# A change to a kernel

A Trainium2 kernel in raw Bass. Each change is traced through the code before it is run; then its result is given, and at the end why.

## The inputs

From the reference program:

~~~python
D_MODEL = 1024
BATCH = 1
SEQ = 256
DEPTH = 1
D_MIX = D_MODEL
HG_WIDTH = D_MIX // 2
HG_DK = 128
HG_DV = 128
HG_HEADS = HG_WIDTH // HG_DV
HG_CHUNK = 64
NSA_WIDTH = D_MIX - HG_WIDTH
NSA_DH = 64
NSA_HEADS = NSA_WIDTH // NSA_DH
NSA_KV_HEADS = 2
NSA_GROUP = NSA_HEADS // NSA_KV_HEADS
CMP_LEN = 32
CMP_STRIDE = 16
SLC_LEN = 64
SLC_TOPK = 16
WIN = 512
Q_BLOCK = 128
PLE_DIM = 256
PEER_HEADS = 8
PEER_NKEYS = 128
PEER_N = PEER_NKEYS * PEER_NKEYS
PEER_DKEY = 256
PEER_TOPK = 16
PEER_TOKEN_BLOCK = 128
EPS = 1e-6
KV_WIDTH = NSA_KV_HEADS * NSA_DH
SPLIT_SIZES = (HG_WIDTH, HG_WIDTH, HG_WIDTH, HG_WIDTH, NSA_WIDTH,
               KV_WIDTH, KV_WIDTH, KV_WIDTH, KV_WIDTH, KV_WIDTH, KV_WIDTH, 3 * NSA_HEADS)
SPLIT_POINTS = tuple(int(v) for v in np.cumsum(SPLIT_SIZES)[:-1])
D_IN = int(sum(SPLIT_SIZES))
DEPTH_2 = 2
SB_HEADS = 8
SB_HEAD_DIM = 64
SB_WIDTH = SB_HEADS * SB_HEAD_DIM
RET_HEADS = 4
RET_HEAD_DIM = 128
RET_WIDTH = RET_HEADS * RET_HEAD_DIM
def setup_inputs(seed=0):
    out = dict(first_inputs(seed))
    for name, value in second_inputs(seed + 1).items():
        if name != "x":
            out[name + "_2"] = value
    return out
def setup_inputs(seed=0):
    import zlib
    import numpy as np
    out = dict(_drawn_inputs(seed))
    spreads = {}
    factors = {'hg_lb_logits': 4.315,
     'hg_out_norm': 3.004,
     'nsa_q_norm': 2.741,
     'nsa_k_norm': 2.976,
     'ple_gate_norm': 8.0,
     'sb_q_gain_2': 8.0,
     'sb_k_gain_2': 8.0,
     'ret_out_gain_2': 7.243,
     'gla_b_alpha_2': 3.708,
     'gla_out_gain_2': 7.808,
     'ffn_norm_g_2': 3.412,
     'ffn_conv_b_2': 8.0}
    for name, (base, spread) in spreads.items():
        noise = np.random.default_rng([zlib.crc32(name.encode()), seed]).standard_normal(out[name].shape)
        drawn = base * np.exp(spread * noise) if base else spread * noise
        out[name] = __import__('jax').numpy.asarray(drawn.astype(out[name].dtype))
    for name, factor in factors.items():
        out[name] = (out[name] * factor).astype(out[name].dtype)
    return out
~~~

## The kernel

This version passes the check below. Parts that the changes do not touch are left out, as marked.

~~~python
from contextlib import ExitStack
import numpy as np
import concourse.bass as bass
from concourse import mybir
F32 = mybir.dt.float32
U32 = mybir.dt.uint32
F32R = mybir.dt.float32r
I32 = mybir.dt.int32
ALU = mybir.AluOpType
ACT = mybir.ActivationFunctionType
X = mybir.AxisListType.X
P = 128
T, D = 256, 1024
TT, KD = T // P, D // P
EPS = 1e-6
# ... lines 16 to 22 stand in the diff
CMP_LEN, CMP_STRIDE = 32, 16
NCMP = (T - CMP_LEN) // CMP_STRIDE + 1
PH, NK, TOPK = 8, 128, 16
PAIRS = PH * TOPK
# ... lines 27 to 44 left out
FCH = FT // 2
FHALF = 2048
FUNITS = 3 * FCH
HQ, HF, HI, HGT, NQ, NKC, NVC, NKS, NVS, NKW, NVW, NGATE, D_IN1 = (
    0, 512, 1024, 1536, 2048, 2560, 2688, 2816, 2944, 3072, 3200, 3328, 3352)
RING = 3
G_MIX, G_LB, FIRST_ROWS = 0, 8, 16
G_OUT1, G_PLE, G_MIX2, G_FFN2, G_OUT2, G_OUT3 = 16, 24, (32, 40), (48, 56), 64, 72
# ... lines 53 to 55 left out
C_COLS = {}
# ... lines 57 to 65 left out
def shape_constants():
    c = np.zeros((P, C_WIDTH), np.float32)
    def put(name, a):
        lo, hi = C_COLS[name]
# ... lines 70 to 105 left out
CHUNK_AT = {}
# ... lines 107 to 109 left out
def bank_plan():
    used, plan, turn = [0, 0], [], 0
    for name, c in CHUNKS:
        if name.startswith("down") or name in ("w_out", "peer_wq"):
            plan.append((OWN, tuple(used)))
        elif name == "ple_proj":
# ... lines 116 to 119 left out
            used[turn] += 1
            turn = 1 - turn
    return plan
PLAN = bank_plan()
# ... lines 124 to 134 stand in the diff
                home[len(units)] = places[name][at]
                units.append((CHUNK_AT[name] + n, half))
                at += 1
# ... lines 138 to 143 stand in the diff
ROOTS = ["mix1", "nsa_qk", "hg", "kc", "nsa_o0", "peer0", "nsa_o1", "peer1", "ple", "mix2a", "sbqk", "ret", "ffn2a", "mix2b", "gla", "ffn2b"]
TURNS = ["mix1", "ple", "mix2a", "out2", "ffn2a", "mix2b", "out3", "ffn2b"]
TILE_TURNS = [("out1", 0), ("peer", 0), ("out1", 1), ("peer", 1)]
TILE_BANK = {("out1", 0): 2, ("peer", 0): 2, ("out1", 1): 0, ("peer", 1): 2}
TURN_GAIN = {"mix1": G_MIX, "out1": G_OUT1, "peer": None, "ple": G_PLE, "mix2a": G_MIX2[0], "out2": G_OUT2,
             "ffn2a": G_FFN2[0], "mix2b": G_MIX2[1], "out3": G_OUT3, "ffn2b": G_FFN2[1]}
BY_CHUNK = {"mix2a": None, "ffn2a": "even_w_out", "ffn2b": "odd_w_out"}
NORMS = ["mix1", "peer0", "peer1", "ple", "mix2a", "ffn2a", "mix2b", "ffn2b"]
N_ROW_DMAS = 24
def two_blocks(nc, a, consts, out):
    with ExitStack() as ctx:
        def sb(name, shape, dt=F32):
            return ctx.enter_context(nc.sbuf_tensor(name, shape, dt))
        def sem(name):
            return ctx.enter_context(nc.semaphore(name))
        h = sb("h", [P, TT, D])
        with ExitStack() as rounded:
            m_lo, m_hi = (rounded.enter_context(nc.sbuf_tensor(n_, [P, KD, T], F32R)) for n_ in ("m_lo", "m_hi"))
# ... lines 162 to 172 stand in the diff
                ("mixed", [P, TT, D]),
                ("proj", [P, 7168]),
                ("arena", [P, 8, 1024]),
                ("k2tok", [P, TT, HH * DK]),
                ("state", [P, 3, HH * GLA_DV]),
                ("wX", [P, 4096])))
        w_hi = [sb(f"w_hi{j}", [P, FHALF], F32R) for j in range(2)]
        w_lo = [sb(f"w_lo{j}", [P, FHALF], F32R) for j in range(2)]
# ... lines 181 to 185 left out
            lo_ring = rounded.enter_context(nc.sbuf_tensor("lo_ring", [P, RING, 4096], F32R))
# ... lines 187 to 191 left out
        gcol = sb("gcol", [P, 96])
# ... lines 193 to 215 left out
        ps = ctx.enter_context(nc.psum_tensor("ps", [P, 8, 512], F32))
        psf = ps[:].rearrange("p b n -> p (b n)")
# ... lines 218 to 222 left out
        def grid(ap, b, c):
            return ap.rearrange("p (b c) -> p b c", b=b, c=c)
        def tokens(lo, n, tt=None):
# ... lines 226 to 230 left out
        vblock = state[0:NH * NCMP, 0, 512:1024].rearrange("p (h d) -> p h d", h=NH)
        pc = state[:, 1, 512:512 + TT * NH * NCMP].rearrange("p (t n) -> p t n", t=TT)
        pcT = state[0:NH * NCMP, 2, 512:512 + TT * P].rearrange("p (t n) -> p t n", t=TT)
        p_raw, pT = grid(proj[:, 6144:6656], TT, T), grid(proj[:, 6656:7168], 2, T)
        rows = mixed[:].rearrange("p a n -> p (a n)")
        g_rows, cw_rows, pe_rows = rows[:, 0:P], grid(rows[:, P:3 * P], 2, P), grid(rows[:, 3 * P:5 * P], 2, P)
        first_rows = rows[0:FIRST_ROWS, 5 * P:6 * P]
        w1 = wX[:].rearrange("p (k l m) -> p k l m", k=2, l=CMP_LEN)
        keys_raw, keysT = grid(wX[:, 0:2048], 16, P), grid(wX[:, 2048:4096], 16, P)
        ple = grid(wX[:, 0:2048], TT, D)
        xT_rows = xT[:].rearrange("p (t a) n -> p t (a n)", t=TT)
        v_slots = [mixed[:, 0, :], mixed[:, 1, :], xT_rows[:, 0, :], xT_rows[:, 1, :],
# ... lines 243 to 249 stand in the diff
            "gain_in", "ident_in", "consts_in", "first_in", "rows_blank", "rows_in", "w1_in", "small_in", "keys_in", "p_in"))
        x_in = [sem(f"x_in{tt}") for tt in range(TT)]
        chunk_loaded = [sem(f"chunk_loaded{i}") for i in range(RING)]
        chunk_done = sem("chunk_done")
        pair_read = [sem("pair_read0"), sem("pair_read1")]
        cols_turned, cols_ready = sem("cols_turned"), sem("cols_ready")
        h_ready, ss_ready, var_ready, std_ready = map(sem, ("h_ready", "ss_ready", "var_ready", "std_ready"))
        tile_src, tile_turned, xT_low, xT_high = map(sem, ("tile_src", "tile_turned", "xT_low", "xT_high"))
        wo_done, res_added, q_done, q_read = map(sem, ("wo_done", "res_added", "q_done", "q_read"))
        src_ready, src1_ready, turn_done, xT_dve, xT_act, rstd_ready = map(sem, (
            "src_ready", "src1_ready", "turn_done", "xT_dve", "xT_act", "rstd_ready"))
        dve_chain, act_chain = map(sem, ("dve_chain", "act_chain"))
        lb_in, lb_exp = sem("lb_in"), sem("lb_exp")
        sig_ready = sem("sig_ready")
        cl_forget, cl_log, cl_diff, cl_exp, cl_ready = map(sem, ("cl_forget", "cl_log", "cl_diff", "cl_exp", "cl_ready"))
        cl_a_done, cl_a_ready, cl_k2_turned, cl_k2_ready = map(sem, (
            "cl_a_done", "cl_a_ready", "cl_k2_turned", "cl_k2_ready"))
        cl_add_done, cl_state_ready, cl_o_done, cl_o_read = map(sem, (
            "cl_add_done", "cl_state_ready", "cl_o_done", "cl_o_read"))
        qk_ready, qk_turned, qk_read = map(sem, ("qk_ready", "qk_turned", "qk_read"))
        blk_ready, hid_done, hid_ready, kvc_done, kvc_ready = map(sem, (
            "blk_ready", "hid_done", "hid_ready", "kvc_done", "kvc_ready"))
        kcd_ready, kc_turned, kcT_ready, vb_done, vb_ready = map(sem, (
            "kcd_ready", "kc_turned", "kcT_ready", "vb_done", "vb_ready"))
        cs_done, cs_shift, cs_exp, pc_ready, pc_turned, pcT_ready, oc_done = map(sem, (
            "cs_done", "cs_shift", "cs_exp", "pc_ready", "pc_turned", "pcT_ready", "oc_done"))
        s_done, s_shift, s_exp, p_turned, pT_ready, pv_done, o_read = map(sem, (
            "s_done", "s_shift", "s_exp", "p_turned", "pT_ready", "pv_done", "o_read"))
        keys_turned, keysT_ready, sk_done, sk_read, ple_turned, pleT_ready = map(sem, (
            "keys_turned", "keysT_ready", "sk_done", "sk_read", "ple_turned", "pleT_ready"))
        best_exp, idx_ready, dots_done, gelu_done, weights_ready = map(sem, (
            "best_exp", "idx_ready", "dots_done", "gelu_done", "weights_ready"))
        u_landed, v_landed = ([sem(f"{side}_landed{i}") for i in range(GATHER_SLOTS)] for side in "uv")
        u_used, v_pe_used, v_dve_used, diag_ready, token_ready = map(sem, (
            "u_used", "v_pe_used", "v_dve_used", "diag_ready", "token_ready"))
        sb_z, sb_l, sb_sp, sb_suf, sb_t, sb_w, sb_wm, sb_o, ret_s, ret_d, ret_o = map(sem, (
# ... lines 286 to 292 stand in the diff
        weights = {}
        for name in ("w_in", "w_out", "peer_wq", "ple_gate_w", "even_w_in", "even_w_out", "odd_w_in", "odd_w_out"):
            src = a[name if name in a else name + "_2"]
            weights[name] = src[0].rearrange("(k p) n -> p k n", p=P)
# ... lines 297 to 299 left out
        def unit_scores(u):
            return proj[:, 2048 + 512 * u:2048 + 512 * (u + 1)]
        def token_tile(tt):
            return psf[:, 512 * TOKEN_BANK[tt]:512 * TOKEN_BANK[tt] + D]
# ... lines 304 to 307 left out
        def product_slot(i):
            name, c = CHUNKS[i]
            n = chunk_width(name, c)
            return slot(i)[:, 0:KD * n].rearrange("p (k n) -> p k n", k=KD)
        def mix_weights(j):
            i, half = MIX_UNITS[j]
            name, c = CHUNKS[i]
            n = chunk_width(name, c)
            if MIX_HOME[j][0] == "key":
                place_ = (slice(0, KD), slice(0, n))
            elif by_features_chunk(i):
                place_ = (slice(0, KD), slice(half * n // 2, (half + 1) * n // 2))
            else:
                place_ = (slice(half * KD // 2, (half + 1) * KD // 2), slice(0, n))
            w, lo = (t[:, i % RING, 0:KD * n].rearrange("p (k n) -> p k n", k=KD)[:, place_[0], place_[1]] for t in (ring, lo_ring))
            kind, at = MIX_HOME[j]
            if kind == "proj":
# ... lines 325 to 331 stand in the diff
        def by_features_chunk(i):
            return CHUNK_AT["odd_w_in"] <= i < CHUNK_AT["odd_w_in"] + 3
        def mix_free(j):
            i, half = MIX_UNITS[j]
            if half == 0 and MIX_HOME[j][0] != "key":
                return mix_done, sum(1 for i_, half_ in MIX_UNITS[:j + 1] if half_ == 0 and MIX_HOME[MIX_AT[i_, 0]][0] != "key")
            return chunk_done, i + 1
        def unit_weights(j):
            layer, k = j // FUNITS, j % FUNITS
            if k < 2 * FCH:
                i, lo = CHUNK_AT[f"up{layer}"] + k // 2, FHALF * (k % 2)
# ... lines 343 to 362 left out
        def _(sp):
            for tt in range(TT):
                sp.dma_start(h[:, tt, :], a["x"][0, tt * P:(tt + 1) * P, :]).then_inc(x_in[tt], 16)
            for i, (name, c) in enumerate(CHUNKS):
                if i >= RING:
                    sp.wait_ge(chunk_done, i - RING + 1)
                if name == "ple_proj":
                    dst, src = slot(i)[:, 0:2048].rearrange("p (k n) -> p k n", k=2), a["ple_proj"][0].rearrange("(k p) n -> p k n", p=P)
                    sp.dma_start(dst, src).then_inc(chunk_loaded[i % RING], 16)
                elif name.startswith("up"):
                    dst = slot(i).rearrange("p (u k n) -> p u k n", u=2, k=KD)
                    sp.dma_start(dst, weights[name][:, :, :, 256 * c:256 * c + 256].rearrange("p k u n -> p u k n")).then_inc(chunk_loaded[i % RING], 16)
                elif name.startswith("down"):
                    dst = slot(i)[:, 0:2048].rearrange("p (k n) -> p k n", k=2)
                    sp.dma_start(dst, weights[name][:, 2 * c:2 * c + 2, :]).then_inc(chunk_loaded[i % RING], 16)
                else:
                    n = chunk_width(name, c)
                    sp.dma_start(product_slot(i), weights[name][:, :, 512 * c:512 * c + n]).then_inc(chunk_loaded[i % RING], 16)
# ... lines 381 to 384 left out
        def _(pe):
            mm = nc.tensor.matmul
            def turn(name):
# ... lines 388 to 390 left out
                if name in NORMS:
                    pe.wait_ge(src1_ready, [m for m in NORMS if not m.startswith("peer")].index(name) + 1)
                for b in range(4):
# ... lines 394 to 397 left out
                    last.then_inc(turn_done, 1)
# ... lines 399 to 408 left out
            def tile_ready(name, tt, k):
                if k % 4 == 0:
                    pe.wait_ge((xT_low, xT_high)[k // 4], TILE_TURNS.index((name, tt)) + 1)
# ... lines 412 to 419 left out
            def begin(i):
                turn_, used = PLAN[i]
                pe.wait_ge(chunk_loaded[i % RING], 16 * (i // RING + 1))
# ... lines 423 to 425 left out
            def by_tokens(i, lo, n, col0):
                w = product_slot(i)
                for tt in range(TT):
                    o = psf[:, 1024 * PLAN[i][0] + 512 * tt + col0:][:, 0:n]
# ... lines 430 to 433 left out
            def by_features(i, tiles, m=P):
                w = product_slot(i)
                for j in range(tiles):
                    o = psf[0:m, 1024 * PLAN[i][0] + T * j:][:, 0:T]
                    for k in range(KD):
# ... lines 439 to 445 stand in the diff
                pe.wait_ge(mix_lo, j + 1)
                features, key = by_features_chunk(i), MIX_HOME[j][0] == "key"
                for tile in range(1 if key else 2):
                    for step, (w, x_) in enumerate(((hi, m_hi), (lo, m_hi), (hi, m_lo))):
                        if step not in steps:
                            continue
                        if i == MIX_FIRST[turn_name] and step == 2:
                            pe.wait_ge(m_lo_ready, MIX_TURNS.index(turn_name) + 1)
                        for k in range(lo.shape[1]):
                            if features:
                                x_ready(k)
                                m = min(P, w.shape[2])
                                o = psf[0:m, 1024 * PLAN[i][0] + T * (2 * half + tile):][:, 0:T]
                                last = mm(o, w[:, k, tile * P:tile * P + m], x_[:, k, :], start=(step == k == 0), stop=(step == 2 and k == KD - 1))
                            else:
                                k_ = half * KD // 2 + k
                                x_ready(k_)
# ... lines 463 to 469 stand in the diff
                if i in MIX_FIRST.values() and not by_features_chunk(i):
                    for steps in ((0, 1), (2,)):
                        for half in range(2):
                            split_unit(i, half, steps, steps == (2,))
                else:
                    for half in range(2 if (i, 1) in MIX_AT else 1):
                        split_unit(i, half, (0, 1, 2), True)
            def chunk_products(n, q1, k1, k2):
                pe.wait_ge(cl_ready, n + 1)
                for hd in range(HH):
                    for tt in range(TT):
                        for cc in range(2):
                            at = slice(tt * P + cc * CH, tt * P + cc * CH + CH)
# ... lines 483 to 515 left out
            def head_turns(n, src, count, bank0):
                for j in range(count):
# ... lines 518 to 520 left out
                    if j % 2:
                        last.then_inc(qk_turned, 1)
# ... lines 523 to 528 left out
            for c in range(7):
# ... lines 530 to 541 left out
                last.then_inc(chunk_done, 1)
# ... lines 543 to 553 left out
            for side in (0, 1):
                pe.wait_ge(pair_read[side], PLAN[i0 + 7][1][side])
# ... lines 556 to 589 left out
            pe.wait_ge(qk_read, 4)
            qT, kT = grid(block(2), 4, T), block(6).rearrange("p (a g t) -> p a g t", a=2, g=NG)
            def half(hd):
# ... lines 593 to 646 left out
            def tile_out(tt, steps=()):
                i1 = CHUNK_AT["w_out"]
                at = slice(tt * P, (tt + 1) * P)
                for c in range(2):
                    begin(i1 + c)
                    for k in range(KD):
# ... lines 653 to 655 left out
                        if k == KD - 1:
                            last.then_inc(chunk_done if tt else wo_done, 1)
                        if (c, k) in steps:
                            attention_step(steps[c, k])
            def tile_query(c, tt, bank):
# ... lines 661 to 668 left out
                last.then_inc(chunk_done if tt else q_done, 1)
            def both_queries(c, bank):
# ... lines 671 to 676 left out
                last.then_inc(chunk_done, 1)
# ... lines 678 to 730 left out
            last.then_inc(chunk_done, 1)
# ... lines 732 to 748 left out
            for c in range(2):
                split_product(CHUNK_AT["ple_gate_w"] + c)
            filler(4, 6)
            turn("mix2a")
            i1 = CHUNK_AT["even_w_in"]
# ... lines 754 to 760 stand in the diff
            def sticks(u):
                at = slice(DH * (u % 2), DH * (u % 2) + DH)
                mm(ps[:, 4 + u % 2, 0:T], skT[at, u // 2, 0:P], sqT[at, u // 2, :], start=True, stop=True)
                mm(ps[:, 4 + u % 2, T:T + P], skT[at, u // 2, P:T], sqT[at, u // 2, P:T], start=True, stop=True).then_inc(sb_z, 1)
# ... lines 765 to 784 left out
            def head_step(i):
                if i >= 2:
                    stuck(i - 2)
                if i < NH:
                    suffixes(i)
                if i + 2 < NH:
                    sticks(i + 2)
            free = 1 - PLAN[i1 + 6][0]
            def rope_turns(kind):
                pe.wait_ge(qk_ready, 3 + kind)
                if kind == 0:
                    pe.wait_ge(pair_read[free], PLAN[i1 + 7][1][free])
                else:
                    pe.wait_ge(qk_read, 9)
                for j in range(HH):
                    for tt in range(TT):
# ... lines 801 to 825 stand in the diff
                    if i < 2:
                        pe.wait_ge(qk_read, 10)
                    else:
                        pe.wait_ge(ret_d, i - 1)
                    o = psf[:, 1024 * free + 512 * (i % 2):][:, 0:T + P]
                    mm(o[:, 0:T], rT[:, 4 + i, 0:P], rT[:, i, :], start=True, stop=True)
                    mm(o[:, T:T + P], rT[:, 4 + i, P:T], rT[:, i, P:T], start=True, stop=True).then_inc(ret_s, 1)
                if i >= 1:
# ... lines 834 to 836 left out
                    v_ = [tokens(2560 + u * DK, DK, tt) for tt in range(TT)]
                    mm(ps[:, 4, u * DK:(u + 1) * DK], d_[:, 0:P], v_[0], start=True, stop=True)
                    mm(ps[:, 5, u * DK:(u + 1) * DK], d_[:, P:T], v_[0], start=True, stop=False)
                    mm(ps[:, 5, u * DK:(u + 1) * DK], d_[:, T:T + P], v_[1], start=False, stop=True).then_inc(ret_o, 1)
# ... lines 841 to 847 left out
            def conv_ffn(layer):
# ... lines 849 to 851 left out
                for c in range(FCH):
                    begin(i1 + c)
                    for u in range(2):
                        j = FUNITS * layer + 2 * c + u
                        hi, lo = (w[:].rearrange("p (k n) -> p k n", k=KD) for w in unit_split(j))
# ... lines 857 to 864 left out
                        last.then_inc(unit_done if u == 0 else chunk_done, 1)
                i1 = CHUNK_AT[f"down{layer}"]
                for c in range(FCH):
                    begin(i1 + c)
                    pe.wait_ge(hidden_ready, layer * FCH + c + 1)
                    hi, lo = (w[:].rearrange("p (k n) -> p k n", k=2) for w in unit_split(FUNITS * layer + 2 * FCH + c))
# ... lines 871 to 876 left out
                    last.then_inc(chunk_done, 1)
# ... lines 878 to 883 left out
            adds, outs = [[4, 7], [5, 6], [4, 7]], [[4, 5], [6, 7]]
# ... lines 885 to 913 left out
        def _(act):
# ... lines 915 to 936 left out
            def scaled(name):
                k = ROOTS.index(name)
                act.wait_ge(rstd_ready, k + 1)
                do(hn[:, 1, :], h[:, 1, :], ACT.Copy, scale=rstd[:, k, 1:2]).then_inc(src1_ready, 1)
# ... lines 941 to 944 left out
            def turn(name):
                n, g = TURNS.index(name), TURN_GAIN[name]
                for b in (1, 3):
                    act.wait_ge(turn_done, 4 * n + b + 1)
                    for k in (2 * b, 2 * b + 1):
                        col = G_ONE if g is None else g + k
                        last = do(turned_to(name)[:, k, :], ps[:, 4 + b, (k % 2) * T:(k % 2 + 1) * T], ACT.Copy,
                                  scale=gcol[:, col:col + 1])
                    last.then_inc(xT_act, 1)
            def mix_cast(j, *first):
                i, home = MIX_UNITS[j][0], MIX_HOME[j]
                act.wait_ge(chunk_loaded[i % RING], 16 * (i // RING + 1))
                before = [j_ for j_ in range(j) if MIX_HOME[j_] == home]
                if before:
                    act.wait_ge(*mix_free(before[-1]))
                for wait in first:
                    act.wait_ge(*wait)
                w, _, hi = mix_weights(j)
                if MIX_HOME[j][0] == "proj":
                    w = w.rearrange("p (t k) n -> p t k n", t=TT)
                do(hi, w, ACT.Copy).then_inc(mix_hi, 1)
            def chunk(i):
                act.wait_ge(chunk_done, i + 1)
                return pair(PLAN[i][0]).rearrange("p (t n) -> p t n", t=TT)
            def copy_tokens(i, col, n=512):
                src = chunk(i)
                do(tokens(col, n), src[:, :, 0:n], ACT.Copy).then_inc(pair_read[PLAN[i][0]], 1)
# ... lines 972 to 983 left out
            def keys_to_tokens(n):
                for tt in range(TT):
                    act.wait_ge(cl_k2_turned, 2 * n + tt + 1)
                    do(k2tok[:, tt, :], ps[:, 5 + tt, :], ACT.Copy).then_inc(cl_k2_ready, 1)
            lo, hi = C_COLS["ident"]
            act.dma_start(cst[:, lo:hi], consts[:, lo:hi]).then_inc(ident_in, 16)
            act.dma_start(first_rows[G_MIX:G_MIX + KD, :], a["mix_norm"][0].rearrange("(r c) -> r c", c=P)).then_inc(first_in, 16)
            act.dma_start(first_rows[G_LB:G_LB + 2 * HH, :], a["hg_lb_logits"].rearrange("l (r c) -> (l r) c", c=P)).then_inc(first_in, 16)
            act.dma_start(cst[:, hi:C_WIDTH], consts[:, hi:C_WIDTH]).then_inc(consts_in, 16)
# ... lines 993 to 999 left out
            act.wait_ge(chunk_done, i0 + 1)
            do(block(0), pair(PLAN[i0][0]), ACT.Sigmoid).then_inc(sig_ready, 1)
            act.wait_ge(chunk_done, i0 + 2)
            do(block(1), pair(PLAN[i0 + 1][0]), ACT.Sigmoid).then_inc(sig_ready, 1)
# ... lines 1004 to 1013 left out
            do(tokens(NKS, T), src[:, 1, :].rearrange("p (t n) -> p t n", t=TT), ACT.Copy).then_inc(pair_read[PLAN[i0 + 5][0]], 1)
            src = chunk(i0 + 6)
            do(gates[:], src[:, :, T:T + 24], ACT.Sigmoid)
            do(tokens(NKW, T), src[:, :, 0:T], ACT.Copy).then_inc(pair_read[PLAN[i0 + 6][0]], 1)
# ... lines 1018 to 1020 left out
            for b, g in enumerate((G_NQ, G_NQ, G_KS, G_KW)):
                act.wait_ge(qk_turned, b + 1)
                dst = block(2)[:, 512 * b:512 * b + 512] if b < 2 else block(6)[:, 512 * (b - 2):512 * (b - 1)]
                do(dst, ps[:, 4 + b, :], ACT.Copy, scale=gcol[:, g:g + 1]).then_inc(qk_read, 1)
# ... lines 1025 to 1039 left out
            def tile_square(tt, c):
                act.wait_ge(res_added, 2 * tt + c + 1)
                at = slice(512 * c, 512 * c + 512)
# ... lines 1043 to 1045 left out
            def tile_turn(name, tt, halves):
                n, bank, g = TILE_TURNS.index((name, tt)), TILE_BANK[name, tt], TURN_GAIN[name]
                for half_ in halves:
                    act.wait_ge(tile_turned, 2 * n + half_ + 1)
                    for k in range(4 * half_, 4 * half_ + 4):
                        col = G_ONE if g is None else g + k
                        last = do(xT[:, k, tt * P:(tt + 1) * P], ps[:, bank + half_, k % 4 * P:(k % 4 + 1) * P], ACT.Copy,
                                  scale=gcol[:, col:col + 1])
                    last.then_inc((xT_low, xT_high)[half_], 1)
            def weights_copied(u):
                nk = (u // NH + 1) * P
                act.wait_ge(p_turned, u + 1)
                do(block(3)[:, (u % 2) * 512:][:, 0:512].rearrange("p (a n) -> p a n", a=2)[:, :, 0:nk],
                   ps[:, 6 + u % 2, :].rearrange("p (a n) -> p a n", a=2)[:, :, 0:nk], ACT.Copy).then_inc(pT_ready, 1)
            def query(c, src, tiles=slice(0, TT)):
                if tiles == slice(0, 1):
                    act.wait_ge(q_done, c + 1)
                else:
                    act.wait_ge(chunk_done, CHUNK_AT["peer_wq"] + c + 1)
                dst = proj[:, (c % 2) * 1024:(c % 2 + 1) * 1024].rearrange("p (j t n) -> p j t n", j=2 * HPAIR, t=TT)[:, :, tiles, :]
                do(dst, src.rearrange("p (j t n) -> p j t n", j=2 * HPAIR, n=P), ACT.Copy).then_inc(q_read, 1)
            def scores_out(u):
                place_ = SK_ORDER.index(u)
                act.wait_ge(sk_done, place_ + 1)
                do(unit_scores(u), ps[:, 4 + place_ % SCORE_BANKS, :], ACT.Copy).then_inc(sk_read, 1)
            def token_copied(tt):
                act.wait_ge(tile_src, TILE_TURNS.index(("peer", tt)) + 1)
                if tt == 0:
                    act.wait_ge(keysT_ready, 1)
                else:
                    act.wait_ge(pair_read[1], PLAN[CHUNK_AT["ple_proj"] + 1][1][1])
                do(token_tile(tt), hn[:, tt, :], ACT.Copy).then_inc(token_ready, 1)
# ... lines 1078 to 1093 left out
            do(wX[:, 2048:4096], psf[:, 2048:4096], ACT.Copy).then_inc(keysT_ready, 1)
# ... lines 1095 to 1114 left out
            do(pT.rearrange("p k t -> p (k t)"), ps[:, 0, :], ACT.Copy).then_inc(pleT_ready, 1)
            act.wait_ge(chunk_done, CHUNK_AT["ple_proj"] + 1)
            for side in (0, 1):
                do(ple[:, side, :], pair(side), ACT.Copy).then_inc(pair_read[side], 1)
# ... lines 1119 to 1129 left out
            for u in range(UNITS):
                for b in range(UROWS):
# ... lines 1132 to 1139 left out
                    if v_on_pe(u, b):
# ... lines 1141 to 1144 left out
                        do(diags[n % DIAGS], ident, ACT.Copy, scale=gatew[:, u * UROWS + b:u * UROWS + b + 1]).then_inc(diag_ready, 1)
# ... lines 1146 to 1150 left out
            even = MIX_AT[CHUNK_AT["even_w_in"], 0]
            mix_cast(even)
            mix_cast(even + 1)
            for c in range(2):
                act.wait_ge(chunk_done, i1 + c + 1)
                do(proj[:, c * 1024:(c + 1) * 1024], pair(PLAN[i1 + c][0]), ACT.Sigmoid).then_inc(pair_read[PLAN[i1 + c][0]], 1)
                if c == 0:
                    mix_cast(even + 2)
                    mix_cast(even + 3)
            squares("mix2a")
            root("mix2a", TT)
            scaled("mix2a")
# ... lines 1163 to 1176 stand in the diff
                act.wait_ge(qk_turned, 4 + b + 1)
                do(block(b // 2)[:, 512 * (b % 2):512 * (b % 2) + 512], ps[:, 4 + b, :], ACT.Copy,
                   scale=gcol[:, g:g + 1]).then_inc(qk_read, 1)
            W = T + P
            free = 1 - PLAN[i1 + 6][0]
            outs = MIX_AT[CHUNK_AT["even_w_out"], 0]
            chain = 0
            for i in range(NH + 1):
                if i < NH:
# ... lines 1186 to 1192 left out
                    do(e, e, ACT.Exp, scale=-1.0).then_inc(act_chain, 1)
# ... lines 1194 to 1198 left out
                    act.wait_ge(sb_t, u + 1)
                    if u >= 2:
                        act.wait_ge(sb_o, u - 1)
                    do(block(6 + u % 2)[:, W:2 * W], block(4 + u % 2)[:, W:2 * W], ACT.Exp).then_inc(sb_w, 1)
# ... lines 1203 to 1216 stand in the diff
            do(block(5)[:, 0:512], ps[:, 4, :], ACT.Square).then_inc(ret_sq, 1)
            act.wait_ge(ret_gated, 1)
            do(block(5)[:, 512:1024], ps[:, 5, :], ACT.Square).then_inc(ret_sq, 1)
            root("ret", TT * HH)
            turn("out2")
            def conv_ffn(layer):
                name, j = "ffn2" + "ab"[layer], FUNITS * layer
                act.wait_ge(chunk_done, CHUNK_AT[("even_w_out", "odd_w_out")[layer]] + 1)
# ... lines 1225 to 1230 left out
                for c in range(FCH):
# ... lines 1232 to 1237 left out
                    do(g_hi[:, 2 * c:2 * c + 2, :], e, ACT.Copy).then_inc(g_hi_ready, 1)
                for k in range(2 * FCH + 2, FUNITS):
                    cast(j + k)
            def cast(j):
                i, w = unit_weights(j)
                act.wait_ge(chunk_loaded[i % RING], 16 * (i // RING + 1))
# ... lines 1244 to 1246 left out
                do(w_hi[j % 2][:], w, ACT.Copy).then_inc(hi_ready, 1)
# ... lines 1248 to 1258 left out
            act.wait_ge(chunk_done, i1 + 1)
            do(gaT[:], pair(PLAN[i1][0])[0:16, 0:T], ACT.Copy).then_inc(pair_read[PLAN[i1][0]], 1)
            mix_cast(odd + 4)
            act.wait_ge(chunk_done, i1 + 2)
            do(block(0), pair(PLAN[i1 + 1][0]), ACT.Copy, scale=DK ** -0.5).then_inc(pair_read[PLAN[i1 + 1][0]], 1)
# ... lines 1264 to 1269 left out
            do(block(5), block(5), ACT.Exp, scale=-1.0).then_inc(act_chain, 1)
# ... lines 1271 to 1274 left out
            act.wait_ge(chunk_done, i1 + 3)
            do(block(2), pair(PLAN[i1 + 2][0]), ACT.Copy).then_inc(pair_read[PLAN[i1 + 2][0]], 1)
# ... lines 1277 to 1288 left out
            do(tokens(2048, 512), src, ACT.Silu).then_inc(pair_read[PLAN[i1 + 5][0]], 1)
            outs = MIX_AT[CHUNK_AT["odd_w_out"], 0]
# ... lines 1291 to 1297 left out
            do(tokens(2560, 512), src, ACT.Silu).then_inc(pair_read[PLAN[i1 + 6][0]], 1)
# ... lines 1299 to 1304 left out
        def _(dve):
            v = nc.vector
            links = [0]
            def link(ins):
                links[0] += 1
                ins.then_inc(dve_chain, 1)
                dve.wait_ge(dve_chain, links[0])
# ... lines 1312 to 1343 left out
            def tile_residual(tt):
                for c in range(2):
                    if tt == 0:
                        dve.wait_ge(wo_done, c + 1)
                    else:
                        dve.wait_ge(chunk_done, CHUNK_AT["w_out"] + c + 1)
# ... lines 1350 to 1359 left out
            def turn(name):
                n, g = TURNS.index(name), TURN_GAIN[name]
                for b in (0, 2):
                    dve.wait_ge(turn_done, 4 * n + b + 1)
# ... lines 1364 to 1368 left out
            def residual(name, first_unit=None):
                i1 = CHUNK_AT[name]
                for c in range(2):
                    if c and first_unit is not None:
                        split(first_unit)
                        split(first_unit + 1)
                    dve.wait_ge(chunk_done, i1 + c + 1)
                    o = h[:, :, 512 * c:512 * (c + 1)]
                    v.tensor_tensor(o, o, pair(PLAN[i1 + c][0]).rearrange("p (t n) -> p t n", t=TT), ALU.add)\
                        .then_inc(pair_read[PLAN[i1 + c][0]], 1)
            def split(j):
                w = unit_weights(j)[1]
                dve.wait_ge(hi_ready, j + 1)
# ... lines 1382 to 1390 stand in the diff
                dve.wait_ge(xT_dve, 2 * (n + 1))
                dve.wait_ge(xT_act, 2 * (n + 1))
                for k in range(KD):
                    ins = v.scalar_tensor_tensor(m_lo[:, k, :], ps[:, 4 + k // 2, (k % 2) * T:(k % 2 + 1) * T], gcol[:, g + k:g + k + 1],
                                                 m_hi[:, k, :].bitcast(F32), ALU.mult, ALU.subtract)
                ins.then_inc(m_lo_ready, 1)
# ... lines 1397 to 1449 left out
            v.tensor_copy(gcol[:, 0:FIRST_ROWS], ps[:, 0, 0:FIRST_ROWS]).then_inc(cols_ready, 1)
# ... lines 1451 to 1464 left out
            v.scalar_tensor_tensor(block(0), pair(PLAN[i0][0]), DK ** -0.5, block(0), ALU.mult, ALU.mult).then_inc(pair_read[PLAN[i0][0]], 1)
            dve.wait_ge(sig_ready, 2)
            for hd in range(HH):
                f = grid(block(1), HH, T)[:, hd, :]
                ins = v.tensor_scalar(f, f, lbw[:, 5, hd:hd + 1], lbw[:, 0, hd:hd + 1], ALU.mult, ALU.add)
                if hd == 0:
                    ins.then_inc(pair_read[PLAN[i0 + 1][0]], 1)
# ... lines 1472 to 1478 left out
            v.tensor_tensor(gate, src, gate, ALU.mult).then_inc(pair_read[PLAN[i0 + 3][0]], 1)
# ... lines 1480 to 1644 left out
            def best_keys(u, hd):
                dve.wait_ge(sk_read, SK_ORDER.index(u) + 1)
# ... lines 1647 to 1701 left out
            def expert_sum(tt):
# ... lines 1703 to 1706 left out
                v.tensor_tensor(h[:, tt, :], h[:, tt, :], psf[:, 2048 + D * tt:2048 + D * (tt + 1)], ALU.add).then_inc(h_ready, 1)
# ... lines 1708 to 1781 left out
            for j in (0, 1):
                mix_split(even + j)
            for c in range(2):
                if c:
                    for j in (2, 3):
                        mix_split(even + j)
                dve.wait_ge(*read_out(i1 + c))
                g_ = grid(proj[:, c * 1024:(c + 1) * 1024], TT, 512)
                link(v.tensor_tensor(g_, g_, ple[:, :, 512 * c:512 * (c + 1)], ALU.mult))
                v.tensor_tensor(h[:, :, 512 * c:512 * (c + 1)], h[:, :, 512 * c:512 * (c + 1)], g_, ALU.add).then_inc(h_ready, 1)
            norm("mix2a")
            turn("mix2a")
            mix_low("mix2a")
            for j in (4, 5):
                mix_split(even + j)
            i1 = CHUNK_AT["even_w_in"]
            dve.wait_ge(*read_out(i1))
            dve.wait_ge(*read_out(i1 + 1))
            k = ROOTS.index("sbqk")
            for tt in range(TT):
                ins = v.tensor_tensor(block(4 + tt), tokens(0, 1024, tt), tokens(0, 1024, tt), ALU.mult)
            link(ins)
            link(v.tensor_reduce(std[:, k, 0:32], grid(block(4, 2), 32, DH), X, ALU.add))
# ... lines 1805 to 1809 left out
            def rope(tt, kind):
                dve.wait_ge(*read_out(i1 + 3 + kind))
                shape = (P, HH, 64)
                at = slice(HH * kind * P, HH * (kind + 1) * P)
                x_, o, t_ = (x.rearrange("p (h e d) -> p h e d", h=HH, e=2) for x in (
                    tokens(1536 + 512 * kind, 512, tt), rot[:, tt, at], rot_sin[:, tt, at]))
# ... lines 1816 to 1818 left out
                v.tensor_tensor(o[:, :, 0, :], x_[:, :, 0, :], cos, ALU.mult)
                link(v.tensor_tensor(o[:, :, 1, :], x_[:, :, 1, :], cos, ALU.mult))
                v.tensor_tensor(o[:, :, 0, :], o[:, :, 0, :], t_[:, :, 0, :], ALU.subtract)
# ... lines 1822 to 1827 stand in the diff
            def diagonal(ap):
                return grid(ap, 3, P)[:, 0:3:2, :]
            strict = cview("sbmask").unsqueeze(1).broadcast_to((P, 2, P))
            for i in range(NH + 3):
# ... lines 1832 to 1850 left out
                if i in (3, 4, 6, 7):
                    rope(i % 2 if i > 4 else i - 3, i // 5)
                if i >= 3:
# ... lines 1854 to 1862 stand in the diff
                    dve.wait_ge(ret_o, i - 1)
                dc = grid(cview("decay"), HH, T)[:, i, :]
                s_ = psf[:, 1024 * free + 512 * (i % 2):][:, 0:W]
# ... lines 1866 to 1873 left out
            k = ROOTS.index("ret")
            link(v.tensor_reduce(std[:, k, 0:TT * HH], grid(block(5), TT * HH, DK), X, ALU.add))
            r = rsqrt("ret", std[:, k, 0:TT * HH], TT * HH, width=DK)
            v.tensor_tensor(mixed[:, :, 512:1024].rearrange("p t (h d) -> p t h d", h=HH), block(4).rearrange("p (t h d) -> p t h d", t=TT, h=HH),
# ... lines 1878 to 1884 stand in the diff
                two = slice(2 * c, 2 * c + 2)
                dve.wait_ge(g_hi_ready, layer * FCH + c + 1)
                v.tensor_tensor(g_lo[:, two, :], conv[:, c % 2], g_hi[:, two, :].bitcast(F32), ALU.subtract).then_inc(hidden_ready, 1)
            def conv_ffn(layer):
# ... lines 1889 to 1891 left out
                n, g = TURNS.index(name), TURN_GAIN[name]
                dve.wait_ge(xT_dve, 2 * (n + 1))
                dve.wait_ge(xT_act, 2 * (n + 1))
                for k in range(KD):
                    ins = v.scalar_tensor_tensor(x_lo[:, k, :], ps[:, 4 + k // 2, (k % 2) * T:(k % 2 + 1) * T], gcol[:, g + k:g + k + 1],
# ... lines 1897 to 1899 left out
                for c in range(FCH):
# ... lines 1901 to 1917 left out
                    dve.wait_ge(chunk_done, i1 + c + 1)
                    split(j + 2 * c + 3)
                    dve.wait_ge(conv_silu, layer * FCH + c + 1)
                    v.tensor_tensor(e, e, v_, ALU.mult).then_inc(pair_read[PLAN[i1 + c][0]], 1)
# ... lines 1922 to 1926 left out
                dve.wait_ge(chunk_done, CHUNK_AT[f"down{layer}"] + FCH)
                for tt in range(TT):
                    v.tensor_tensor(h[:, tt, :], h[:, tt, :], psf[:, 2048 + D * tt:2048 + D * (tt + 1)], ALU.add).then_inc(down_read, 1)
# ... lines 1930 to 1953 left out
            outs = MIX_AT[CHUNK_AT["odd_w_out"], 0]
# ... lines 1955 to 1964 left out
            for half_ in range(2):
                dve.wait_ge(*read_out(i1 + 5 + half_))
                at = slice(512 * half_, 512 * half_ + 512)
# ... lines 1968 to 1977 left out
        def _(pool):
# ... lines 1979 to 2014 left out
            pool.wait_ge(tile_src, TILE_TURNS.index(("out1", 1)) + 1)
# ... lines 2016 to 2061 left out
~~~

## The check

Each version is built for the chip and then run in the instruction-level simulator with its race detector on. The run must end, and the outputs must be finite and agree with the reference within bounds. A version can fail by a data race, a semaphore race, a deadlock, NaN or inf, wrong values, a read of memory that it has not written, or a refusal by the build. The simulator fills memory that was never written with NaN and refuses most reads of bytes that still belong to an earlier tile. The race detector takes semaphore waits and drains, with what follows from them, as order. Queue order serves between TensorE's matmuls and transposes, except in the row-tile case below; on another engine it does not order a compute instruction's write after an earlier compute instruction's read, whatever the distance. It also counts as data races, when nothing orders them, two engines on one PSUM bank and 32-partition quadrant, reads included; two matmuls from different row tiles of one tiling mode into one bank and quadrant; and two Pool instructions in which different Q7 cores both read or both write the same 16 partitions, the cores being counted from each operand's start partition. A wait on an engine's compute instruction covers its earlier compute instructions. Most reads of SBUF or PSUM bytes last written under another tensor's name are refused, padding included.

## Change 1, to the kernel above

~~~diff
--- before.py
+++ after.py
@@ -16,7 +16,7 @@
 BIG = 1e30
 CH = 64
 NCH = T // CH
-STICK_EVERY = 6
+STICK_EVERY = 18
 HH, DK = 4, 128
 HG_DV, GLA_DV = 128, 256
 NH, NG, DH = 8, 2, 64
@@ -124,11 +124,12 @@
 def split_plan():
     units, home = [], {}
     places = {"ple_gate_w": (("arena", 0), ("arena", 2), ("arena", 4), ("arena", 6)),
-              "even_w_in": (("wX", 1), ("mixed", 0), ("arena", 2), ("arena", 0), ("wX", 1), ("mixed", 0)),
-              "even_w_out": (("wX", 1), ("proj", 0), ("arena", 6), ("wX", 0)),
+              "even_w_in": (("wX", 1), ("mixed", 0), ("arena", 2), ("arena", 0), ("wX", 1), ("mixed", 0)) +
+              (("state", 0), ("arena", 2), ("wX", 1), ("proj", 0)) * 2,
+              "even_w_out": (("state", 0), ("wX", 1), ("arena", 6), ("wX", 0)),
               "odd_w_in": (("key", 0), ("up_x", 0), ("up_x", 1)) + (("wX", 0), ("wX", 1), ("mixed", 0)) * 3 + (("wX", 0),),
               "odd_w_out": (("wX", 1), ("wX", 0), ("arena", 0), ("arena", 2))}
-    for name, chunks in (("ple_gate_w", 2), ("even_w_in", 3), ("even_w_out", 2), ("odd_w_in", 7), ("odd_w_out", 2)):
+    for name, chunks in (("ple_gate_w", 2), ("even_w_in", 7), ("even_w_out", 2), ("odd_w_in", 7), ("odd_w_out", 2)):
         at = 0
         for n in range(chunks):
             for half in range(1 if name == "odd_w_in" and n == 0 else 2):
@@ -138,6 +139,8 @@
     return units, home
 MIX_UNITS, MIX_HOME = split_plan()
 MIX_AT = {unit: j for j, unit in enumerate(MIX_UNITS)}
+STICK_UNITS = [MIX_AT[CHUNK_AT["even_w_in"] + c, half] for c in range(3, 7) for half in range(2)]
+CAST_ON_VECTOR = STICK_UNITS[1::2]
 MIX_FIRST = {"ple": CHUNK_AT["ple_gate_w"], "mix2a": CHUNK_AT["even_w_in"], "out2": CHUNK_AT["even_w_out"],
              "mix2b": CHUNK_AT["odd_w_in"], "out3": CHUNK_AT["odd_w_out"]}
 MIX_TURNS = list(MIX_FIRST)
@@ -162,11 +165,11 @@
         hn = sb("hn", [P, TT, D])
         xT = sb("xT", [P, KD, T])
         with ExitStack() as rounded:
-            hi_mixed, hi_proj, hi_arena, _, hi_wX = (rounded.enter_context(nc.sbuf_tensor(*t)) for t in (
+            hi_mixed, hi_proj, hi_arena, hi_state, hi_wX = (rounded.enter_context(nc.sbuf_tensor(*t)) for t in (
                 ("hi_mixed", [P, FHALF], F32R),
                 ("hi_proj", [P, 7168], F32R),
                 ("hi_arena", [P, 8, 1024], F32R),
-                ("beside_state", [P, TT * HH * DK + 3 * HH * GLA_DV], F32),
+                ("hi_state", [P, 2, FHALF], F32R),
                 ("hi_wX", [P, 2, FHALF], F32R)))
         with ExitStack() as outside_ffn:
             mixed, proj, arena, k2tok, state, wX = (outside_ffn.enter_context(nc.sbuf_tensor(*t, F32)) for t in (
@@ -243,7 +246,6 @@
                    wX[:, 2048:3072], wX[:, 3072:4096], proj[:, 0:1024], proj[:, 1024:2048]]
         rot, rot_sin = (wX[:, 0:2048].rearrange("p (t n) -> p t n", t=TT),
                         state[:].rearrange("p c n -> p (c n)")[:, 1024:3072].rearrange("p (t n) -> p t n", t=TT))
-        raw = [grid(t, 4, T)[:, k, :] for t in (k2tok[:].rearrange("p t n -> p (t n)"), state[:, 0, :]) for k in range(4)]
         squared = state[:, 0:2, :]
         diags = [state[:, 2, P * j:P * (j + 1)] for j in range(DIAGS)]
         gain_in, ident_in, consts_in, first_in, rows_blank, rows_in, w1_in, small_in, keys_in, p_in = map(sem, (
@@ -286,7 +288,7 @@
             "sb_z", "sb_l", "sb_sp", "sb_suf", "sb_t", "sb_w", "sb_wm", "sb_o", "ret_s", "ret_d", "ret_o"))
         conv_ready, conv_silu, hidden_ready, x_lo_ready = map(sem, ("conv_ready", "conv_silu", "hidden_ready", "x_lo_ready"))
         hi_ready, lo_ready, g_hi_ready, unit_done, down_read = map(sem, ("hi_ready", "lo_ready", "g_hi_ready", "unit_done", "down_read"))
-        mix_hi, mix_lo, mix_done, m_lo_ready, raw_ready = map(sem, ("mix_hi", "mix_lo", "mix_done", "m_lo_ready", "raw_ready"))
+        mix_hi, mix_lo, mix_done, m_lo_ready = map(sem, ("mix_hi", "mix_lo", "mix_done", "m_lo_ready"))
         sb_read, ret_sq, ret_gated = map(sem, ("sb_read", "ret_sq", "ret_gated"))
         gla_sq = sem("gla_sq")
         ple_sig, alpha_done, alpha_read, out_stored = map(sem, ("ple_sig", "alpha_done", "alpha_read", "out_stored"))
@@ -325,7 +327,7 @@
                 return w, lo, hi_proj[:].rearrange("p (t n) -> p t n", t=TT)[:, :, 0:1024].rearrange("p t (k n) -> p t k n", k=2)
             hi = {"key": lambda: hi_key[:], "up_x": lambda: (x_hi, x_lo)[at][:].rearrange("p k t -> p (k t)"),
                   "arena": lambda: hi_arena[:, at:at + 2, :].rearrange("p a n -> p (a n)"),
-                  "mixed": lambda: hi_mixed[:], "wX": lambda: hi_wX[:, at, :]}[kind]()
+                  "mixed": lambda: hi_mixed[:], "wX": lambda: hi_wX[:, at, :], "state": lambda: hi_state[:, at, :]}[kind]()
             return w, lo, hi.rearrange("p (k n) -> p k n", n=w.shape[2])
         def row_of(w, k):
             return w[:, k, :] if len(w.shape) == 3 else w[:, k // 2, k % 2, :]
@@ -439,7 +441,7 @@
                         x_ready(k)
                         last = mm(o, w[:, k, j * P:j * P + m], xT[:, k, :], start=(k == 0), stop=(k == KD - 1))
                 return last
-            def split_unit(i, half, steps, last_step):
+            def split_unit(i, half, steps, last_step, behind=None):
                 j = MIX_AT[i, half]
                 _, lo, hi = mix_weights(j)
                 turn_name = [m for m in MIX_TURNS if MIX_FIRST[m] <= i][-1]
@@ -463,7 +465,11 @@
                                 o = psf[:, 1024 * PLAN[i][0] + 512 * tile:][:, 0:512]
                                 last = mm(o, x_[:, k_, tile * P:(tile + 1) * P], row_of(w, k), start=(step == k_ == 0),
                                           stop=(step == 2 and k_ == KD - 1), skip_group_check=True)
-                if last_step:
+                            if behind is not None:
+                                if last_step and (tile, step, k) == (1, 2, KD // 2 - 1):
+                                    last.then_inc(chunk_done if half else mix_done, 1)
+                                behind()
+                if last_step and behind is None:
                     last.then_inc(chunk_done if half or key else mix_done, 1)
             def split_product(i):
                 begin(i)
@@ -754,7 +760,6 @@
             for c in range(3):
                 split_product(i1 + c)
             pe.wait_ge(qk_ready, 2)
-            pe.wait_ge(raw_ready, 1)
             head_turns(1, lambda j, tt: tokens(j * P, P, tt), 8, 4)
             sqT, skT = grid(block(0), 4, T), grid(block(1), 4, T)
             rT = grid(block(2, 2), 8, T)
@@ -801,25 +806,22 @@
                         last = nc.tensor.transpose(psf[:, 1024 * free + j * T + tt * P:][:, 0:P],
                                                    rot[:, tt, (HH * kind + j) * P:(HH * kind + j + 1) * P], ident)
                 last.then_inc(qk_turned, 1)
-            n = 0
+            products_done = [0]
+            def stick_steps():
+                products_done[0] += 1
+                n = products_done[0]
+                if n == STICK_EVERY:
+                    pe.wait_ge(qk_read, 8)
+                    sticks(0)
+                    sticks(1)
+                elif n % STICK_EVERY == 0 and n // STICK_EVERY - 2 < NH + 1:
+                    head_step(n // STICK_EVERY - 2)
+                if n in (3 * 48 + 12, 3 * 48 + 42):
+                    rope_turns(n % 48 // 24)
             for c in range(3, 7):
                 begin(i1 + c)
-                w = product_slot(i1 + c)
-                for tt in range(TT):
-                    o = psf[:, 1024 * PLAN[i1 + c][0] + 512 * tt:][:, 0:512]
-                    for k in range(KD):
-                        last = mm(o, raw[k][:, tt * P:(tt + 1) * P], w[:, k, :], start=(k == 0), stop=(k == KD - 1))
-                        n += 1
-                        if k == KD - 1 and tt == TT - 1:
-                            last.then_inc(chunk_done, 1)
-                        if n == STICK_EVERY:
-                            pe.wait_ge(qk_read, 8)
-                            sticks(0)
-                            sticks(1)
-                        elif n % STICK_EVERY == 0 and n // STICK_EVERY - 2 < NH + 1:
-                            head_step(n // STICK_EVERY - 2)
-                        if c == 6 and n % 16 in (4, 14):
-                            rope_turns(n % 16 // 8)
+                for half in range(2):
+                    split_unit(i1 + c, half, (0, 1, 2), True, stick_steps)
             head_step(NH + 1)
             for i in range(HH + 1):
                 if i < HH:
@@ -1163,14 +1165,11 @@
             turn("mix2a")
             i1 = CHUNK_AT["even_w_in"]
             mix_cast(even + 4)
-            for k in range(KD):
-                if k % 4 == 0:
-                    act.wait_ge(turn_done, 4 * TURNS.index("mix2a") + 4)
-                last = do(raw[k], ps[:, 4 + k // 2, (k % 2) * T:(k % 2 + 1) * T], ACT.Copy, scale=gcol[:, G_MIX2[0] + k:G_MIX2[0] + k + 1])
-            last.then_inc(raw_ready, 1)
             mix_cast(even + 5)
             for c in range(3):
                 copy_tokens(i1 + c, 512 * c)
+                if c == 1:
+                    mix_cast(STICK_UNITS[0])
                 if c == 1:
                     root("sbqk", 32)
             for b, g in enumerate((G_SBQ, G_SBQ, G_SBK, G_SBK)):
@@ -1203,14 +1202,17 @@
                 if i in (2, 5, 7):
                     c = 3 + (2, 5, 7).index(i)
                     copy_tokens(i1 + c, 512 * c)
-                if i in (6, 7):
-                    mix_cast(outs + i - 6, (qk_turned, 8))
+                if i in (0, 3, 5):
+                    mix_cast(STICK_UNITS[(2, 4, 6)[(0, 3, 5).index(i)]])
+                if i == 7:
+                    mix_cast(outs)
                 if i == NH:
                     for kind in range(2):
                         act.wait_ge(qk_turned, 8 + kind + 1)
                         do(block(2 + kind), pair(free), ACT.Copy).then_inc(qk_read, 1)
             src = chunk(i1 + 6)
             do(tokens(3072, 512), src, ACT.Silu).then_inc(pair_read[PLAN[i1 + 6][0]], 1)
+            mix_cast(outs + 1)
             mix_cast(outs + 2, (sb_o, NH))
             mix_cast(outs + 3, (qk_turned, 10))
             act.wait_ge(ret_o, HH)
@@ -1382,9 +1384,16 @@
                 v.tensor_tensor(w_lo[j % 2][:], w, w_hi[j % 2][:].bitcast(F32), ALU.subtract).then_inc(lo_ready, 1)
             def mix_split(j):
                 w, lo, hi = mix_weights(j)
-                dve.wait_ge(mix_hi, j + 1)
                 if MIX_HOME[j][0] == "proj":
                     w, lo = (x.rearrange("p (t k) n -> p t k n", t=TT) for x in (w, lo))
+                if j in CAST_ON_VECTOR:
+                    i = MIX_UNITS[j][0]
+                    dve.wait_ge(chunk_loaded[i % RING], 16 * (i // RING + 1))
+                    dve.wait_ge(*mix_free([j_ for j_ in range(j) if MIX_HOME[j_] == MIX_HOME[j]][-1]) if MIX_HOME[j] in [MIX_HOME[j_] for j_ in range(j)]
+                                else (qk_turned, 8))
+                    link(v.tensor_copy(hi, w))
+                else:
+                    dve.wait_ge(mix_hi, sum(j_ not in CAST_ON_VECTOR for j_ in range(j + 1)))
                 v.tensor_tensor(lo, w, hi.bitcast(F32), ALU.subtract).then_inc(mix_lo, 1)
             def mix_low(name):
                 n, g = TURNS.index(name), TURN_GAIN[name]
@@ -1822,6 +1831,8 @@
                 ins = v.tensor_tensor(o[:, :, 1, :], o[:, :, 1, :], t_[:, :, 1, :], ALU.add)
                 if tt == TT - 1:
                     ins.then_inc(qk_ready, 1)
+            mix_split(STICK_UNITS[0])
+            mix_split(STICK_UNITS[1])
             free, gate = 1 - PLAN[i1 + 6][0], tokens(3072, 512)
             outs = MIX_AT[CHUNK_AT["even_w_out"], 0]
             W = T + P
@@ -1854,9 +1865,10 @@
                     u = i - 3
                     dve.wait_ge(sb_o, u + 1)
                     v.tensor_copy(mixed[:, :, u * DH:(u + 1) * DH], grid(ps[:, 6 + u % 2, W:512], TT, DH)).then_inc(sb_read, 1)
-                if i >= NH:
-                    if i < NH + 2:
-                        mix_split(outs + i - NH)
+                if i in (1, 2, 3, 4, 5, 7):
+                    mix_split(STICK_UNITS[2 + (1, 2, 3, 4, 5, 7).index(i)])
+                if i == NH + 1:
+                    mix_split(outs)
             for i in range(HH):
                 dve.wait_ge(ret_s, i + 1)
                 if i >= 2:
@@ -1878,7 +1890,7 @@
                             grid(r, TT, HH).unsqueeze(3).broadcast_to((P, TT, HH, DK)), ALU.mult).then_inc(src_ready, 1)
             turn("out2")
             mix_low("out2")
-            for j in (2, 3):
+            for j in (1, 2, 3):
                 mix_split(outs + j)
             residual("even_w_out", 0)
             def hidden_low(layer, c):
~~~

### Trace

1. The diff, in its order.
- `STICK_EVERY` goes from 6 to 18.
- `split_plan`: `even_w_in` is now split for all 7 chunks. New homes are state 0, arena 2, wX 1, proj 0, twice. `even_w_out` becomes state 0, wX 1, arena 6, wX 0.
- `STICK_UNITS` and `CAST_ON_VECTOR` are new.
- `beside_state` becomes `hi_state`, F32R.
- `raw` and `raw_ready` are removed.
- `mix_weights` gains the "state" kind.
- `split_unit` gains `behind`.
- PE: chunks 3 to 6 use `split_unit` with `stick_steps`; the `raw_ready` wait goes.
- ACT: casts of stick units are added, and the `outs` casts move.
- DVE: `mix_split` can cast itself; splits are added before and in the head loop, and `outs + 1` moves past `mix_low`.

2. Unit numbers. `ple_gate_w` has 0 to 3, `even_w_in` 4 to 17, `even_w_out` 18 to 21. `STICK_UNITS` is 10 to 17, and the Vector casts are 11, 13, 15, 17. The homes for 10 to 17 are state, arena 2, wX 1, proj, state, arena 2, wX 1, proj. The tuple has 6 + 8 = 14 entries for 14 units, and `odd_w_in` has 13 for 13.

3. Space. `beside_state` was 2·4·128 + 3·4·256 = 1024 + 3072 = 4096 words, and `hi_state` is 2·2048 = 4096. Nothing shifts. `hi_state[:, 0, :]` covers `k2tok` and `state[:, 0, :]`, exactly where `raw` lay. `rot_sin` starts at flat column 1024 of `state`, which is `hi_state[:, 1, :]`; no unit has state 1. No overlap.

4. Order of casts and splits. ACT casts 4 to 9, 10 (after the copy of c = 1), 12, 14, 16 at i = 0, 3, 5, 18 at i = 7, then 19, 20, 21. DVE splits 10 and 11 before the loop, 12 to 17 at i = 1, 2, 3, 4, 5, 7, 18 at i = 9, then 19 to 21. Both are ascending, so PE's `mix_lo, j + 1` stays exact. DVE waits for `mix_hi` at the number of units not cast on Vector: 11 for unit 10, 12 for unit 12, which is the 12th ACT cast. The counts agree.

5. Product count. One chunk runs 2 halves · 2 tiles · 3 steps · 4 k = 48, four chunks 192. The increment sits at `(tile, step, k) == (1, 2, KD // 2 - 1)`, k = 3, the last matmul of a half, before `behind()`. Half 0 raises `mix_done`, half 1 `chunk_done`. `mix_free` counts all half-0 units that are not key, so the four new `mix_done` increments match its new sums. `start=(step == k_ == 0)` holds once per bank, at half 0. The sticks go to banks 4 and up, so the zero region of an open group is not cleared.

6. Could the interleaving deadlock? `sticks(0)` and `sticks(1)` run at n = 18, inside unit 10, whose split is before DVE's loop. `head_step(0)` is at 36, step 1 at 54, 2 at 72, 3 at 90, 4 at 108, 5 at 126, 6 at 144, 7 at 162, 8 at 180. DVE iteration i needs roughly the suffixes of i - 1 and `sb_o` of i - 2, both from `head_step(i - 1)`.
- Unit 12 is needed at n = 49; DVE i = 1 needs n = 36.
- Unit 13 at 73; i = 2 needs 54.
- Unit 14 at 97; i = 3 needs 72, and ACT i = 3 waits for `sb_t` 3 of the same stage.
- Unit 15 at 121; i = 4 needs 90.
- Unit 16 at 145; i = 5 needs 108.
- Unit 17 at 169; i = 7 needs 144.
Each supply precedes its demand. Loads also close: unit 16's chunk c = 6 needs c = 3 done, n = 48; unit 18's chunk needs c = 4 done, n = 96.

7. Rope turns. They fire at n = 156 with kind 12 // 24 = 0 and at n = 186 with 42 // 24 = 1. The first waits for the read of c = 5, made by ACT at i = 7. That iteration needs `sb_t` 7 and `sb_o` 5, supplied by `head_step(6)` at 144, and `chunk_done` of c = 5, raised at 144. The second waits for `qk_read` 9, from ACT i = 8, which needs `head_step(7)` at 162. The order against head steps equals the earlier 52 and 62 out of 64. No cycle.

8. Does dropping `raw_ready` expose banks 4 to 7 to `head_turns`? The removed ACT copies were the reads it guarded. The remaining reads are the turn copies and `mix_low`, and PE has waited for `m_lo_ready` in chunk 0 of `mix2a`; DVE itself waited for `xT_act` before that. Closed.

9. Slot reuse.
- arena 2, unit 11: DVE waits `mix_free(6)`. Unit 15 waits `mix_free(11)`, chunk c = 3 done. ACT writes `rT` to `block(2 + kind)` at i = 8, after `copy_tokens` of c = 5 at i = 7, hence after unit 15's last reader.
- state: unit 14 waits for `mix_free(10)`, unit 18 for `mix_free(14)`. Unit 10 has no earlier user by name; ACT writes it after the c = 1 chunk finished, later than the old `raw` write.
- wX 1: 12 after 8, 16 after 12, 19 after 16. `rot` is columns 0 to 2047, disjoint.
- proj: unit 13 has no predecessor, so it waits `(qk_turned, 8)`, the end of the Q and K turns that read columns 0 to 1023. DVE's own earlier reads are ordered through `qk_ready` and PE. Later code reads columns from 1024 up. Unit 17 waits for chunk c = 4.

10. Shapes for proj: hi is [P, 2, 2, 512], and `w` and `lo` are rearranged before both the copy and the subtraction. PE's `lo` is 3-D with 4 rows, and `row_of` handles both. `link(v.tensor_copy(hi, w))` puts a semaphore between the cast and the read of `hi`; the Trainium skill's page on VectorE says its DRAIN alone does not make such a read safe. The cast rounds to F32R on SBUF, legal for Vector.

11. `m_hi` and `m_lo` now live through c = 6. The next visible writers are `turn("out2")` and `mix_low("out2")`, after `turn_done` of later PE instructions; the skill's TensorE page has matmuls complete in program order. Whether a left-out stick or retention line uses `hn` or `xT`, which lie at the same place, is not shown. The same holds for blocks 2 and 3; the printed stick buffers are blocks 0, 1 and 4 to 7.

12. `even_w_out`: split 19 now follows `mix_low("out2")`. That waits only for the turn copies, which precede the out products on PE. PE waits at `mix_lo`, so no cycle forms. Unit 18 is read from state before the `ffn2a` squares can overwrite it, since those need the residual.

13. Values: three-term split products replace full fp32 ones, the form chunks 0 to 2 already take; the error stays small. Weighing up, no fault is found. The riskiest access is unit 13's write over the Q and K token columns, closed by `(qk_turned, 8)`. What remains open is scratch in omitted lines. The forecast is a pass.

Verdict before the run: it passes the check (chance of passing: 82 in 100).

### Result

The version passed the check. It also gave the right result on a Trainium2 chip.

## Why change 1 passed

A near version failed with a data race:

~~~text
RaceCondition: Single-core race (core 0)
READ(lo_ring) without proper synchronization with prior op WRITE(lo_ring) which is DVE instruction #895, but this READ is only synchronized with DVE instructions through #894.
Prior Instruction I-9913 : DVE TensorTensor wait:S[mix_hi]>=11 out=[dt.float32r@lo_ring_set+4096:[[12288, 128], [1, 2048]]] in=[dt.float32@ring_set+4096:[[12288, 128], [1, 2048]], dt.float32@hi_state_set:[[4096, 128], [1, 2048]]] op=AluOpType.subtract  update:S[mix_lo]++1
[cut]
~~~

From that version to this one:

~~~diff
--- before.py
+++ after.py
@@ -1805,5 +1805,4 @@
                 mix_split(even + j)
             i1 = CHUNK_AT["even_w_in"]
-            mix_split(STICK_UNITS[1])
             dve.wait_ge(*read_out(i1))
             dve.wait_ge(*read_out(i1 + 1))
@@ -1834,4 +1833,5 @@
                     ins.then_inc(qk_ready, 1)
             mix_split(STICK_UNITS[0])
+            mix_split(STICK_UNITS[1])
             free, gate = 1 - PLAN[i1 + 6][0], tokens(3072, 512)
             outs = MIX_AT[CHUNK_AT["even_w_out"], 0]
~~~

PE waits for a split by count alone: `pe.wait_ge(mix_lo, j + 1)`. Every `mix_split` adds one to `mix_lo` without naming its unit, so the wait is right only if Vector splits the units in ascending order. This version keeps that with `mix_split(STICK_UNITS[0])` directly followed by `mix_split(STICK_UNITS[1])`: units 10 and 11, after ten earlier splits, make 11 and 12.

The near version called `mix_split(STICK_UNITS[1])` before `dve.wait_ge(*read_out(i1))`. Unit 11 is in `CAST_ON_VECTOR`, so it needs no ACT cast and could go early. Its split made `mix_lo` 11, the very value PE awaits for unit 10. PE could then read `lo_ring` before unit 10 was written there.

The message fits. I-9913 is Vector instruction #895; it waits `S[mix_hi]>=11` and reads `hi_state_set`. That is unit 10: eleven ACT casts, home ("state", 0). The read was ordered only through #894. That #894 is the increment of `qk_ready` that PE awaited is likely, but not printed.

The rule, that a counting semaphore which one engine raises by one each time identifies a producer, at a count below the total, only through that engine's issue order, comes from the code; the message confirms it.

The trace in hindsight. Step 4 decided it: both lists ascend, "so PE's `mix_lo, j + 1` stays exact", and unit 10 waits for `mix_hi` 11, the number in the near message. The trace ranked unit 13's write to proj as riskiest, but it had closed the count too. Step 11 rested on left-out lines: whether `hn`, `xT` or blocks 2 and 3 serve as scratch while the split operands live. Step 13 kept that open. The pass settles it for the checker; the chip run gave the right result.

To carry over. When split or cast work moves between positions or engines and its consumer waits on a shared count, list the producers in issue order and check that increment j + 1 is really unit j's, above all for a unit that no longer waits for another engine's cast.
